# A change to a kernel

A Trainium2 kernel in raw Bass. Each change is traced through the code before it is run; then its result is given, and at the end why.

## The inputs

From the reference program:

~~~python
D_MODEL = 1024
BATCH = 1
SEQ = 512
DEPTH = 2
N_MIXERS = 2
N_RET_LAYERS = (DEPTH + 1) // 2
N_CONV_LAYERS = DEPTH // 2
RET_HEADS = 4
RET_DK = 256
RET_DV = 512
RET_QK = RET_HEADS * RET_DK
RET_V = RET_HEADS * RET_DV
RET_IN = 2 * RET_QK + 2 * RET_V
RET_CHUNK = 128
ROPE_BASE = 10000.0
CONV_WIDTH = 31
MOE_GROUPS = 4
MOE_EXPERTS_PER_GROUP = 8
MOE_EXPERTS = MOE_GROUPS * MOE_EXPERTS_PER_GROUP
MOE_TOPK = 2
MOE_FF = 512
MOE_BLOCK = 128
NORM_EPS = 1e-6
kernel_name = "hybrid_retention_conformer_hmoe"
_drawn_inputs = setup_inputs
def setup_inputs(seed: int = 0) -> dict:
    key = jax.random.key(seed)
    ks = iter(jax.random.split(key, 32))
    D = D_MODEL
    f32 = jnp.float32
    def nrm(shape, scale):
        return jax.random.normal(next(ks), shape, f32) * scale
    x = jax.random.normal(next(ks), (BATCH, SEQ, D), f32)
    offs = jax.random.randint(next(ks), (BATCH, 1), 0, 1024, dtype=jnp.int32)
    positions = (jnp.arange(SEQ, dtype=jnp.int32)[None, :] + offs).astype(jnp.int32)
    return {
        "x": x,
        "positions": positions,
        "norm_mix_g": 1.0 + nrm((DEPTH, D), 0.01),
        "norm_ffn_g": 1.0 + nrm((DEPTH, D), 0.01),
        "ret_w_in": nrm((N_RET_LAYERS, D, RET_IN), D ** -0.5),
        "ret_head_g": 1.0 + nrm((N_RET_LAYERS, RET_V), 0.01),
        "ret_w_out": nrm((N_RET_LAYERS, RET_V, D), RET_V ** -0.5),
        "conv_w_pw1": nrm((N_CONV_LAYERS, D, 2 * D), D ** -0.5),
        "conv_b_pw1": nrm((N_CONV_LAYERS, 2 * D), 0.01),
        "conv_w_dw": nrm((N_CONV_LAYERS, CONV_WIDTH, D), CONV_WIDTH ** -0.5),
        "conv_b_dw": nrm((N_CONV_LAYERS, D), 0.01),
        "conv_ln_g": 1.0 + nrm((N_CONV_LAYERS, D), 0.01),
        "conv_ln_b": nrm((N_CONV_LAYERS, D), 0.01),
        "conv_w_pw2": nrm((N_CONV_LAYERS, D, D), D ** -0.5),
        "conv_b_pw2": nrm((N_CONV_LAYERS, D), 0.01),
        "moe_w_rg": nrm((DEPTH, D, MOE_GROUPS), D ** -0.5),
        "moe_b_rg": nrm((DEPTH, MOE_GROUPS), 0.01),
        "moe_w_re": nrm((DEPTH, D, MOE_EXPERTS), D ** -0.5),
        "moe_b_re": nrm((DEPTH, MOE_EXPERTS), 0.01),
        "moe_w_gate": nrm((DEPTH, MOE_EXPERTS, D, MOE_FF), D ** -0.5),
        "moe_w_up": nrm((DEPTH, MOE_EXPERTS, D, MOE_FF), D ** -0.5),
        "moe_w_down": nrm((DEPTH, MOE_EXPERTS, MOE_FF, D), MOE_FF ** -0.5),
        "final_norm_g": 1.0 + nrm((D,), 0.01),
    }
def setup_inputs(seed=0):
    import zlib
    import numpy as np
    out = dict(_drawn_inputs(seed))
    spreads = {}
    factors = {'ret_head_g': 12.794,
     'conv_b_pw1': 3.908,
     'conv_b_dw': 3.539,
     'conv_ln_g': 33.315,
     'conv_ln_b': 32.31,
     'conv_b_pw2': 21.432,
     'moe_b_rg': 15.118,
     'final_norm_g': 32.057,
     'norm_ffn_g': 5.572,
     'moe_b_re': 4.593}
    for name, (base, spread) in spreads.items():
        noise = np.random.default_rng([zlib.crc32(name.encode()), seed]).standard_normal(out[name].shape)
        drawn = base * np.exp(spread * noise) if base else spread * noise
        out[name] = jnp.asarray(drawn.astype(out[name].dtype))
    for name, factor in factors.items():
        out[name] = (out[name] * factor).astype(out[name].dtype)
    return out
~~~

## The kernel

This version passes the check below. Parts that the changes do not touch are left out, as marked.

~~~python
from contextlib import ExitStack
import numpy as np
import concourse.bass as bass
from concourse import mybir
ALU = mybir.AluOpType
ACT = mybir.ActivationFunctionType
F32 = mybir.dt.float32
I32 = mybir.dt.int32
U32 = mybir.dt.uint32
AX = mybir.AxisListType.X
P = 128
S = 512
D = 1024
NT = S // P
KT = D // P
HEADS, DK, DV = 4, 256, 512
QK, RV = HEADS * DK, HEADS * DV
WIDTH = 31
PAD = WIDTH - 1
NG, NPG = 4, 8
NE = NG * NPG
FF = 512
NL = 2
EPS = 1e-6
BLK = 32
QW = D // 4
NBLK = 64
BIG = 1.0e6
FAR = 1.0e30
SLOT = 4096
NSLOT = 6
C_ID, C_TRI, C_ONE, C_IOTA, C_MOD = 0, 128, 256, 384, 448
C_INV, C_QOFF, C_REV4, C_REV32, C_A, C_TOK = 576, 577, 578, 582, 614, 622
NCONST = 630
G_MIX, G_FFN, G_HEAD, B_PW1, B_DW, LN_G, LN_B, W_DW = 0, 16, 32, 48, 64, 72, 80, 88
NPAR = W_DW + KT * WIDTH
TWO_PI = 6.283185307179586
PI = 3.1415925
ROUND = 12582912.0
TURN = (6.28125, 0.0019350051879882812, 3.0199159819567e-07)
class Link:
    def __init__(self, eng, sem):
        self.eng, self.sem, self.n = eng, sem, 0
    def sent(self, ins):
        ins.then_inc(self.sem, 1)
        self.n = self.n + 1
    def wait(self):
        self.eng.wait_ge(self.sem, self.n)
    def done(self, ins):
        self.sent(ins)
        self.wait()
def program(nc, x_in, pos_in, const_in, decay_in, par_in, w_in, w_out, w_pw1, w_pw2, b_pw2,
            w_router, b_router, w_gate, w_up, w_down, g_final, out):
    with ExitStack() as ctx:
        def sb(name, shape, dt=F32):
            return ctx.enter_context(nc.sbuf_tensor(name, shape, dt))
        def sem(name):
            return ctx.enter_context(nc.semaphore(name))
        def sems(name, n):
            return [sem(f"{name}{i}") for i in range(n)]
        ps = ctx.enter_context(nc.psum_tensor("ps", [P, 8, 512], F32))
        ring = sb("ring", [P, NSLOT, SLOT])
        x = sb("x", [P, NT, D])
        hT = sb("hT", [P, KT, S])
        area_a = sb("area_a", [P, 4096])
        area_b = sb("area_b", [P, KT * (S + PAD)])
        area_c = sb("area_c", [P, 6144])
        trig = sb("trig", [P, 2, S])
        const = sb("const", [P, NCONST])
        par = sb("par", [P, NPAR])
        wr = sb("wr", [P, NL, KT, NG + NE])
        rows = sb("rows", [1, D + NL * (NG + NE)])
        small = sb("small", [P, 64])
        cum = sb("cum", [P, NE + 1], I32)
        idx = sb("idx", [P, 2, NBLK + 1], I32)
        idx_g = sb("idx_g", [P, 1], I32)
        idx_s = sb("idx_s", [P, 1], I32)
        wts = sb("wts", [P, 2, NT])
        hg = sb("hg", [P, QW])
        hgT = sb("hgT", [P, KT, BLK])
        sg_e = sb("sg_e", [P, P])
        a_e = sb("a_e", [P, P])
        aT_e = sb("aT_e", [P, P])
        y_e = sb("y_e", [P, QW])
        ident = const[:, C_ID:C_ID + P]
        tri = const[:, C_TRI:C_TRI + P]
        ones = const[:, C_ONE:C_ONE + P]
        eps = small[:, 0:1]
        ss = small[:, 4:8]
        rt = small[:, 8:12]
        rstd = small[:, 12:16]
        mv = small[:, 16:24]
        stats = small[:, 24:48]
        xn = area_a[:, :].rearrange("p (i d) -> p i d", i=NT)
        sT = area_a[:, 0:2048].rearrange("p (j s) -> p j s", j=NT)
        oT = area_a[:, 2048:4096].rearrange("p (f s) -> p f s", f=NT)
        v = area_b[:, 0:2048].rearrange("p (j s) -> p j s", j=NT)
        sg = area_b[:, 2048:4096].rearrange("p (j s) -> p j s", j=NT)
# ... lines 99 to 104 left out
        sig = area_c[:, 4096:5120].rearrange("p (b s) -> p b s", b=2)
        ytile = [area_a[:, 0:2048], area_a[:, 2048:4096],
                 hT[:, 0:4, :].rearrange("p k s -> p (k s)"), hT[:, 4:8, :].rearrange("p k s -> p (k s)")]
        logits = area_b[:, 0:144].rearrange("p (i e) -> p i e", i=NT)
        le = area_b[:, 144:272].rearrange("p (i e) -> p i e", i=NT)
        eq = area_b[:, 272:400].rearrange("p (i e) -> p i e", i=NT)
        onehot = area_b[:, 400:656]
        before = area_b[:, 656:944]
        work = area_b[:, 944:1200].rearrange("p (j e) -> p j e", j=8)
        group_hot = area_b[:, 1200:1216].rearrange("p (i g) -> p i g", i=NT)
        pick, best, second, gate = (area_b[:, 1216 + 4 * n:1220 + 4 * n] for n in range(4))
        rank, base = area_b[:, 1232:1240], area_b[:, 1240:1248]
        ranki, blki = area_b[:, 1248:1256].bitcast(I32), area_b[:, 1256:1264].bitcast(I32)
        count, blocks, upto = area_b[:, 1264:1296].bitcast(I32), area_b[:, 1296:1328], area_b[:, 1328:1360]
        gfin = area_b[:, 1408:1408 + D]
        slot_hot = area_c[:, 0:1024].rearrange("p (j s) -> p j s", j=8)
        block_hot = area_c[:, 1024:2048].rearrange("p (j b) -> p j b", j=8)
        xn_dram = [nc.dram_tensor(f"xn_dram{l}", [4 * S, QW], F32, kind="Internal").ap() for l in range(NL)]
        y_dram = [nc.dram_tensor(f"y_dram{l}", [8 * S, QW], F32, kind="Internal").ap() for l in range(NL)]
        slot_loaded = sems("slot_loaded", NSLOT)
        x_loaded = sems("x_loaded", NT)
        const_loaded = sem("const_loaded")
        decay_loaded = sem("decay_loaded")
        par_loaded = sem("par_loaded")
        pos_loaded = sem("pos_loaded")
        gfin_loaded = sem("gfin_loaded")
        xn_stored = sems("xn_stored", NL)
        y_loaded = [sems(f"y_loaded{l}_", NT) for l in range(NL)]
        out_stored = sem("out_stored")
        dve_link = sem("dve_link")
        act_link = sem("act_link")
        pool_link = sem("pool_link")
# ... lines 137 to 151 left out
        pw1_mm, sig_ready, u_ready, z_ready, zt_mm, lnroot_ready, lnscale_ready, zn_ready, ztb_mm, zh_ready, \
            pw2_mm, x2_added, pad_zero, dve_conv = (
                sem(n) for n in ("pw1_mm", "sig_ready", "u_ready", "z_ready", "zt_mm", "lnroot_ready",
                                 "lnscale_ready", "zn_ready", "ztb_mm", "zh_ready", "pw2_mm", "x2_added",
                                 "pad_zero", "dve_conv"))
        def both(name):
            return sems(name, NL)
        logit_mm, exp_arg, exp_ready, onehot_ready, rank_mm, cum_ready, spread_ready, idx_mm, idx_ready = (
            both(n) for n in ("logit_mm", "exp_arg", "exp_ready", "onehot_ready", "rank_mm", "cum_ready",
                              "spread_ready", "idx_mm", "idx_ready"))
        scopied = both("scopied")
        gathered, scattered, idx_copied, t1_mm, hgT_ready, gu_mm, silu_ready, act_ready, t2_mm, aT_ready, \
            y_mm, y_ready = (
                both(n) for n in ("gathered", "scattered", "idx_copied", "t1_mm", "hgT_ready", "gu_mm",
                                  "silu_ready", "act_ready", "t2_mm", "aT_ready", "y_mm", "y_ready"))
        after_ret = [128, 64, 64, 64, 0, 0]
        def expert_base(l, s):
            return after_ret[s] + l * (16 * NE // 2 + 16)
        slots_of = [(4, 5, 0), (1, 2, 3)]
        pw1_slot = {0: 4, 2: 5, 1: 0, 3: 1}
# ... lines 172 to 174 left out
        def _(sp):
            def load_columns(s, w, k, lo, n, at=0):
                dst = ring[:, s, 0:k * SLOT // k].rearrange("p (k c) -> p k c", k=k)[:, :, at:at + n]
                sp.dma_start(dst, w[:, bass.ds(lo, n)].rearrange("(k p) c -> p k c", p=P)) \
                    .then_inc(slot_loaded[s], 16)
            def load_rows(s, w, lo, n):
                k = n // P
                dst = ring[:, s, :].rearrange("p (k c) -> p k c", k=k)
                sp.dma_start(dst, w[bass.ds(lo, n), :].rearrange("(k p) c -> p k c", p=P)) \
                    .then_inc(slot_loaded[s], 16)
            def load_head_qk(h):
                load_columns(0, w_in, KT, h * DK, DK)
                load_columns(0, w_in, KT, h * DK + QK, DK, at=DK)
            for i in range(NT):
                sp.dma_start(x[:, i, :], x_in[i * P:(i + 1) * P, :]).then_inc(x_loaded[i], 16)
                if i == 0:
                    sp.dma_start(const[:, :], const_in).then_inc(const_loaded, 16)
            load_head_qk(0)
            sp.dma_start(decay[:, :, :], decay_in.rearrange("h p s -> p h s")).then_inc(decay_loaded, 16)
# ... lines 194 to 215 left out
            for l in range(NL):
# ... lines 217 to 221 left out
                down_l = w_down[l].rearrange("e f d -> (e f) d")
                sp.wait_ge(cum_ready[l], 1)
                if l == 1:
                    sp.dma_start(gfin[:, :], g_final.partition_broadcast(P)).then_inc(gfin_loaded, 16)
                with sp.Fori(1, NE // 2) as pair:
                    for odd in range(2):
                        s_gate, s_up, s_down = slots_of[odd]
                        upto = sp.value_load(cum[0:1, bass.ds(2 * pair + (odd - 1), 1)], min_val=1, max_val=NBLK - 1)
                        e = 2 * pair + odd
                        sp.wait_ge(gu_mm[l], upto)
                        load_rows(s_gate, gate_l, e * D, D)
                        load_rows(s_up, up_l, e * D, D)
                        sp.wait_ge(y_mm[l], upto)
                        load_rows(s_down, down_l, e * FF, FF)
                total = sp.value_load(cum[0:1, NE:NE + 1], min_val=NE, max_val=NBLK - 1)
                last = sp.value_load(cum[0:1, NE - 1:NE], min_val=1, max_val=NBLK - 1)
                if l == 0:
                    sp.wait_ge(gu_mm[l], last)
                    load_columns(pw1_slot[0], w_pw1, KT, 0, 512)
                    load_columns(pw1_slot[2], w_pw1, KT, 1024, 512)
                    sp.wait_ge(y_mm[l], last)
                    load_columns(pw1_slot[1], w_pw1, KT, 512, 512)
                    sp.wait_ge(gu_mm[l], total)
                    load_columns(pw1_slot[3], w_pw1, KT, 1536, 512)
                    load_columns(pw2_slot[0], w_pw2, KT, 0, 512)
                    sp.wait_ge(y_mm[l], total)
                    load_columns(pw2_slot[1], w_pw2, KT, 512, 512)
                sp.wait_ge(scattered[l], 16 * total)
                for i in range(NT):
                    sp.dma_start(ytile[i], y_dram[l].rearrange("(t r) c -> t (r c)", r=8)[i * P:(i + 1) * P, :]) \
                        .then_inc(y_loaded[l][i], 16)
                if l == 0:
                    sp.wait_ge(pw1_mm, 8)
                    load_rows(4, w_gate[1, 0], 0, D)
# ... lines 256 to 268 left out
        def _(pool):
            pool.dma_start(area_b[:, 0:S].bitcast(I32), pos_in.partition_broadcast(P)).then_inc(pos_loaded, 16)
            pool.dma_start(par[:, :], par_in).then_inc(par_loaded, 16)
            pool.dma_start(wr[:, :, :, :], w_router).then_inc(par_loaded, 16)
            pool.dma_start(rows[0:1, 0:D], b_pw2).then_inc(par_loaded, 16)
            pool.dma_start(rows[0:1, D:D + NL * (NG + NE)], b_router).then_inc(par_loaded, 16)
            pool.memset(hg[:, :], 0.0).then_inc(pool_link, 1)
            pool.wait_ge(pool_link, 1)
            gather_bound, scatter_bound = pool.to_reg(4 * S - 1), pool.to_reg(8 * S - 1)
            for l in range(NL):
                def gather(t):
                    pool.tensor_copy(idx_g[:, :], idx[:, 1, bass.ds(t, 1)]).then_inc(idx_copied[l], 1)
                    pool.wait_ge(idx_copied[l], 1 + t)
                    pool.nop(nofuse=True)
                    pool.indirect_dma_start(
                        hg[:, :], None, xn_dram[l], bass.IndirectOffsetOnAxis(ap=idx_g[:, :].bitcast(U32), axis=0),
                        bounds_check=gather_bound, oob_is_err=False).then_inc(gathered[l], 16)
                def scatter(t):
                    pool.tensor_copy(idx_s[:, :], idx[:, 0, bass.ds(t, 1)]).then_inc(scopied[l], 1)
                    pool.wait_ge(scopied[l], 1 + t)
                    pool.wait_ge(y_ready[l], 1 + t)
                    pool.nop(nofuse=True)
                    pool.indirect_dma_start(
                        y_dram[l], bass.IndirectOffsetOnAxis(ap=idx_s[:, :].bitcast(U32), axis=0), y_e[:, :], None,
                        bounds_check=scatter_bound, oob_is_err=False).then_inc(scattered[l], 16)
                pool.wait_ge(idx_ready[l], 1)
                pool.wait_ge(xn_stored[l], 16)
                total = pool.value_load(cum[0:1, NE:NE + 1], min_val=NE, max_val=NBLK - 1)
                gather(0)
                pool.wait_ge(t1_mm[l], 1)
                gather(1)
                with pool.Fori(0, total) as t:
                    pool.wait_ge(t1_mm[l], t + 2)
                    gather(t + 2)
                    scatter(t)
                    pool.wait_ge(scattered[l], 16 * t + 16)
        @block.scalar
        def _(act):
            link = Link(act, act_link)
            def norm_roots(n, x_ready):
                for i in range(NT):
                    x_ready(i)
                    link.done(nc.scalar.activation(xn[:, i, :], x[:, i, :], ACT.Square, accum_out=ss[:, i:i + 1]))
                    nc.scalar.activation(rt[:, i:i + 1], ss[:, i:i + 1], ACT.Sqrt, bias=eps,
                                         scale=1.0 / D).then_inc(root_ready, 1)
            def norm_turned(n, gain):
                for k in range(0, KT, 2):
                    act.wait_ge(hT_mm, KT * n + k + 1)
                    nc.scalar.activation(hT[:, k, :], ps[:, k, :], ACT.Copy,
                                         scale=par[:, gain + k:gain + k + 1]).then_inc(hT_even, 1)
            def expert_blocks(l):
                act.wait_ge(exp_arg[l], 1)
                nc.scalar.activation(small[:, 48:64], small[:, 48:64], ACT.Exp).then_inc(exp_ready[l], 1)
                act.wait_ge(exp_arg[l], 2)
                nc.scalar.activation(small[:, 48:52], small[:, 48:52], ACT.Exp).then_inc(exp_ready[l], 1)
                act.wait_ge(cum_ready[l], 1)
                total = act.value_load(cum[0:1, NE:NE + 1], min_val=NE, max_val=NBLK - 1)
                with act.Fori(0, total) as t:
                    act.wait_ge(gu_mm[l], t + 1)
                    nc.scalar.activation(sg_e[:, :], ps[:, 2, 0:P], ACT.Silu).then_inc(silu_ready[l], 1)
                    act.wait_ge(t2_mm[l], t + 1)
                    nc.scalar.copy(aT_e[:, :], ps[:, 3, 0:P]).then_inc(aT_ready[l], 1)
                    act.wait_ge(y_mm[l], t + 1)
                    nc.scalar.copy(y_e[:, :], ps[:, 4, 0:QW]).then_inc(y_ready[l], 1)
                    act.wait_ge(scattered[l], 16 * t + 16)
            act.wait_ge(const_loaded, 16)
            act.wait_ge(par_loaded, 64)
            act.wait_ge(pad_zero, 1)
            norm_roots(0, lambda i: act.wait_ge(x_loaded[i], 16))
            norm_turned(0, G_MIX)
            act.wait_ge(trig_arg, 1)
            nc.scalar.activation(trig[:, :, :], trig[:, :, :], ACT.Sin).then_inc(trig_ready, 1)
            with act.Fori(0, HEADS) as h:
                for i in range(NT):
                    act.wait_ge(v_mm, 4 * h + (i + 1))
                    nc.scalar.copy(v[:, i, :], ps[:, 4 + i, :]).then_inc(v_ready, 1)
                for i in range(NT):
                    act.wait_ge(g_mm, 4 * h + (i + 1))
# ... lines 347 to 354 left out
                for f in range(NT):
                    act.wait_ge(tr_mm, 4 * h + (f + 1))
                    nc.scalar.activation(oT[:, f, :], ps[:, f, :], ACT.Copy,
                                         scale=par[:, bass.ds(4 * h + (G_HEAD + f), 1)]).then_inc(oT_ready, 1)
                act.wait_ge(out_mm, 8 * h + 8)
            norm_roots(1, lambda i: act.wait_ge(x_added, 8 * (HEADS - 1) + 2 * (i + 1) if i < 2 else 8 * HEADS))
            norm_turned(1, G_FFN)
            expert_blocks(0)
# ... lines 363 to 387 left out
        def _(pe):
            def turn_norm(n):
                for k in range(KT):
                    for i in range(NT):
                        if k == 0:
                            pe.wait_ge(xn_ready, 4 * n + i + 1)
                        last = nc.tensor.transpose(ps[:, k, i * P:(i + 1) * P], xn[:, i, k * P:(k + 1) * P], ident)
                    last.then_inc(hT_mm, 1)
            def wait_norm(n):
                pe.wait_ge(hT_even, 4 * (n + 1))
                pe.wait_ge(hT_odd, 4 * (n + 1))
            def route(l):
                for i in range(NT):
                    at = ps[:, 0, i * 64:i * 64 + NG + NE]
                    for k in range(KT):
                        nc.tensor.matmul(at, hT[:, k, i * P:(i + 1) * P], wr[:, l, k, :], start=(k == 0), stop=False)
                    last = nc.tensor.matmul(at, const[0:1, C_ONE:C_ONE + P],
                                            rows[0:1, D + l * (NG + NE):D + (l + 1) * (NG + NE)],
                                            start=False, stop=True)
                last.then_inc(logit_mm[l], 1)
                pe.wait_ge(onehot_ready[l], 1)
                nc.tensor.matmul(ps[:, 5, 0:8 * NE], tri, onehot[:, :], start=True, stop=False)
                nc.tensor.matmul(ps[:, 5, 0:8 * NE], ones, before[:, 0:8 * NE], start=False, stop=True)
                nc.tensor.matmul(ps[:, 6, 0:NE], ones, before[:, 8 * NE:9 * NE], start=True, stop=True) \
                    .then_inc(rank_mm[l], 1)
                pe.wait_ge(spread_ready[l], 1)
                for j in range(8):
                    last = nc.tensor.matmul(ps[:, 7, 0:P], slot_hot[:, j, :], block_hot[:, j, :],
                                            start=(j == 0), stop=(j == 7))
                last.then_inc(idx_mm[l], 1)
            def turn_block(l, t):
                pe.wait_ge(gathered[l], 16 * t + 16)
                for c in range(2):
                    last = nc.tensor.transpose(ps[:, 1, c * P:(c + 1) * P], hg[:, c * P:(c + 1) * P], ident)
                last.then_inc(t1_mm[l], 1)
            def one_block(l, t, pair, s_gate, s_up, s_down):
                gate_up = ring[:, s_gate:s_gate + 2, :].rearrange("p w (k f) -> p w k f", k=KT)
                down = ring[:, s_down, :].rearrange("p (k d) -> p k d", k=4)
                pe.wait_ge(hgT_ready[l], t + 1)
                for s in (s_gate, s_up):
                    pe.wait_ge(slot_loaded[s], 16 * pair + (expert_base(l, s) + 16))
                for k in range(KT):
                    for g in range(4):
                        last = nc.tensor.matmul(ps[32 * g:32 * g + 32, 2, 0:256], hgT[:, k, :],
                                                gate_up[:, :, k, g * P:(g + 1) * P],
                                                start=(k == 0), stop=(k == KT - 1), tile_position=(0, 32 * g))
                last.then_inc(gu_mm[l], 1)
                turn_block(l, t + 1)
                pe.wait_ge(act_ready[l], t + 1)
                nc.tensor.transpose(ps[:, 3, 0:P], a_e[:, :], ident).then_inc(t2_mm[l], 1)
                pe.wait_ge(aT_ready[l], t + 1)
                pe.wait_ge(slot_loaded[s_down], 16 * pair + (expert_base(l, s_down) + 16))
                for k in range(4):
# ... lines 441 to 445 left out
            def experts(l):
                turn_block(l, 0)
                with pe.Fori(0, NE // 2) as pair:
                    for odd in range(2):
                        slots = slots_of[odd]
                        first = pe.value_load(cum[0:1, bass.ds(2 * pair + odd, 1)], min_val=0, max_val=NBLK - 2)
                        after = pe.value_load(cum[0:1, bass.ds(2 * pair + (odd + 1), 1)], min_val=1, max_val=NBLK - 1)
                        with pe.Fori(first, after) as t:
                            one_block(l, t, pair, *slots)
# ... lines 455 to 537 left out
            for n in range(2):
                s = pw2_slot[n]
                pe.wait_ge(slot_loaded[s], expert_base(1, s))
                for i in range(NT):
# ... lines 542 to 545 left out
                    nc.tensor.matmul(ps[:, m, :], const[0:1, C_ONE:C_ONE + P], rows[0:1, n * 512:(n + 1) * 512],
                                     start=False, stop=True).then_inc(pw2_mm, 1)
            turn_norm(3)
            wait_norm(3)
# ... lines 550 to 552 left out
        def _(dve):
            link = Link(dve, dve_link)
            V = nc.vector
            def scale_norm(n):
                for i in range(NT):
                    dve.wait_ge(root_ready, 4 * n + i + 1)
                    link.done(V.reciprocal(rstd[:, i:i + 1], rt[:, i:i + 1]))
                    if n < 4:
                        V.tensor_scalar(xn[:, i, :], x[:, i, :], rstd[:, i:i + 1], None, ALU.mult) \
                            .then_inc(xn_ready, 1)
                    else:
                        V.scalar_tensor_tensor(out=xn[:, i, :], in0=x[:, i, :], scalar=rstd[:, i:i + 1],
                                               in1=gfin[:, :], op0=ALU.mult, op1=ALU.mult).then_inc(xn_ready, 1)
            def turned_norm(n, gain):
                for k in range(1, KT, 2):
                    dve.wait_ge(hT_mm, KT * n + k + 1)
                    V.tensor_scalar(hT[:, k, :], ps[:, k, :], par[:, gain + k:gain + k + 1], None, ALU.mult) \
                        .then_inc(hT_odd, 1)
            def first_max(l, scores, best, rev, n, oh):
                shape = [P, NT, n]
                link.done(V.tensor_tensor(eq[:, :, 0:n], scores, best.unsqueeze(2).to_broadcast(shape), ALU.is_equal))
                link.done(V.tensor_tensor(eq[:, :, 0:n], eq[:, :, 0:n], rev.unsqueeze(1).to_broadcast(shape), ALU.mult))
                link.done(V.tensor_reduce(pick[:, :], eq[:, :, 0:n], AX, ALU.max))
                link.done(V.tensor_tensor(oh, eq[:, :, 0:n], pick[:, :].unsqueeze(2).to_broadcast(shape), ALU.is_equal))
            def route(l):
# ... lines 578 to 606 left out
                for j in range(8):
                    ins = V.tensor_tensor(before[:, (j + 1) * NE:(j + 2) * NE], before[:, j * NE:(j + 1) * NE],
                                          onehot[:, j * NE:(j + 1) * NE], ALU.add)
                    if j < 7:
                        link.done(ins)
                ins.then_inc(onehot_ready[l], 1)
                dve.wait_ge(exp_ready[l], 2)
                link.done(V.tensor_scalar(second[:, :], small[:, 48:52], 1.0, None, ALU.add))
                link.done(V.reciprocal(second[:, :], second[:, :]))
                link.done(V.tensor_tensor(wts[:, 0, :], second[:, :], gate[:, :], ALU.mult))
                link.done(V.tensor_tensor(wts[:, 1, :], wts[:, 0, :], small[:, 48:52], ALU.mult))
                dve.wait_ge(rank_mm[l], 1)
                link.done(V.tensor_scalar(count[:, :], ps[:, 6, 0:NE], BLK - 1.0, None, ALU.add))
                link.done(V.tensor_single_scalar(count[:, :], count[:, :], 5, ALU.arith_shift_right))
                link.done(V.tensor_scalar(blocks[:, :], count[:, :], 1.0, None, ALU.max))
                link.done(V.tensor_tensor_scan(upto[:, :], blocks[:, :], blocks[:, :], 0.0, ALU.add, ALU.bypass))
                V.tensor_copy(cum[:, 1:NE + 1], upto[:, :]).then_inc(cum_ready[l], 1)
                link.done(V.tensor_tensor(upto[:, :], upto[:, :], blocks[:, :], ALU.subtract))
                rank3 = ps[:, 5, 0:8 * NE].rearrange("p (j e) -> p j e", j=8)
                link.done(V.tensor_tensor(work[:, :, :], rank3, oh, ALU.mult))
                link.done(V.tensor_reduce(rank[:, :], work[:, :, :], AX, ALU.add))
                link.done(V.tensor_tensor(work[:, :, :], oh, upto[:, :].unsqueeze(1).to_broadcast([P, 8, NE]), ALU.mult))
                link.done(V.tensor_reduce(base[:, :], work[:, :, :], AX, ALU.add))
                link.done(V.tensor_copy(ranki[:, :], rank[:, :]))
                link.done(V.tensor_single_scalar(blki[:, :], ranki[:, :], 5, ALU.arith_shift_right))
                link.done(V.tensor_single_scalar(ranki[:, :], ranki[:, :], BLK - 1, ALU.bitwise_and))
                link.done(V.tensor_copy(rank[:, :], ranki[:, :]))
                link.done(V.tensor_tensor(base[:, :], base[:, :], blki[:, :], ALU.add))
                link.sent(V.tensor_tensor(slot_hot[:, :, :],
                                          const[:, C_MOD:C_MOD + P].unsqueeze(1).to_broadcast([P, 8, P]),
                                          rank[:, :].unsqueeze(2).to_broadcast([P, 8, P]), ALU.is_equal))
                link.done(V.tensor_tensor(block_hot[:, :, 0:NBLK],
                                          const[:, C_IOTA:C_IOTA + NBLK].unsqueeze(1).to_broadcast([P, 8, NBLK]),
                                          base[:, :].unsqueeze(2).to_broadcast([P, 8, NBLK]), ALU.is_equal))
                link.done(V.tensor_tensor(block_hot[:, :, NBLK:2 * NBLK], block_hot[:, :, 0:NBLK],
                                          const[:, C_TOK:C_TOK + 8].unsqueeze(2).to_broadcast([P, 8, NBLK]), ALU.mult))
                V.tensor_tensor(block_hot[:, :, 0:NBLK], block_hot[:, :, 0:NBLK],
                                const[:, C_A:C_A + 8].unsqueeze(2).to_broadcast([P, 8, NBLK]), ALU.mult) \
                    .then_inc(spread_ready[l], 1)
                dve.wait_ge(idx_mm[l], 1)
                dve.wait_ge(spread_ready[l], 1)
                table = work[:, 0:4, :].rearrange("p j e -> p (j e)")
                link.done(V.tensor_scalar(table, ps[:, 7, 0:P], 0.0, BIG, ALU.is_equal, ALU.mult))
                link.done(V.tensor_tensor(table, table, ps[:, 7, 0:P], ALU.add))
                V.tensor_scalar(idx[:, :, 0:NBLK], table.rearrange("p (a b) -> p a b", a=2), 4.0, const[:, C_QOFF:C_QOFF + 1],
                                ALU.mult, ALU.add).then_inc(idx_ready[l], 1)
            def turned_block(l, t, gain):
                for c in range(2):
                    ins = V.tensor_tensor(
                        hgT[:, :, :].rearrange("p (q c) s -> p c q s", c=2)[:, c],
                        ps[:, 1, c * P:(c + 1) * P].rearrange("p (q s) -> p q s", q=4),
                        par[:, gain:gain + KT].rearrange("p (q c) -> p c q", c=2)[:, c].unsqueeze(2)
                        .to_broadcast([P, 4, BLK]), ALU.mult)
                ins.then_inc(hgT_ready[l], 1)
            def expert_blocks(l):
                gain = G_FFN + KT * l
                total = dve.value_load(cum[0:1, NE:NE + 1], min_val=NE, max_val=NBLK - 1)
                dve.wait_ge(t1_mm[l], 1)
                turned_block(l, 0, gain)
                with dve.Fori(0, total) as t:
                    dve.wait_ge(silu_ready[l], t + 1)
                    V.tensor_tensor(a_e[:, :], sg_e[:, :], ps[:, 2, P:2 * P], ALU.mult).then_inc(act_ready[l], 1)
                    dve.wait_ge(t1_mm[l], t + 2)
                    dve.wait_ge(gu_mm[l], t + 1)
                    turned_block(l, t + 1, gain)
            def combine(l):
                for i in range(NT):
                    dve.wait_ge(y_loaded[l][i], 16)
                    for k in range(2):
                        ins = V.scalar_tensor_tensor(out=x[:, i, :], in0=ytile[i][:, k * D:(k + 1) * D],
                                                     scalar=wts[:, k, i:i + 1], in1=x[:, i, :],
                                                     op0=ALU.mult, op1=ALU.add)
                        if k == 0:
                            link.done(ins)
                    ins.then_inc(combined, 1)
            V.memset(small[:, 0:4], EPS).then_inc(pad_zero, 1)
            link.done(V.memset(cum[:, 0:1], 0))
            link.done(V.memset(idx[:, :, NBLK:NBLK + 1], int(4 * BIG)))
            dve.wait_ge(const_loaded, 16)
            dve.wait_ge(pos_loaded, 16)
            ang, turns, low, wrap = (tmp[:, n, :] for n in range(4))
            sin, cos = trig[:, 0, :], trig[:, 1, :]
            link.done(V.tensor_copy(ang, area_b[:, 0:S].bitcast(I32)))
            link.done(V.tensor_scalar(ang, ang, const[:, C_INV:C_INV + 1], None, ALU.mult))
            link.done(V.tensor_scalar(turns, ang, 1.0 / TWO_PI, ROUND, ALU.mult, ALU.add))
            link.done(V.tensor_scalar(turns, turns, ROUND, None, ALU.subtract))
            for part in TURN:
                link.done(V.scalar_tensor_tensor(out=ang, in0=turns, scalar=-part, in1=ang, op0=ALU.mult, op1=ALU.add))
            link.done(V.tensor_scalar(low, ang, TWO_PI / 4, None, ALU.add))
            link.done(V.tensor_scalar(wrap, low, PI, -TWO_PI, ALU.is_gt, ALU.mult))
            link.done(V.tensor_tensor(low, low, wrap, ALU.add))
            link.done(V.tensor_scalar(sin, ang, PI, -PI, ALU.min, ALU.max))
            V.tensor_scalar(cos, low, PI, -PI, ALU.min, ALU.max).then_inc(trig_arg, 1)
# ... lines 700 to 704 left out
            with dve.Fori(0, HEADS) as h:
                for n, dst in enumerate((qT, kT)):
# ... lines 707 to 715 left out
                    V.tensor_tensor(dst[:, 0, :], tmp[:, 0, :], tmp[:, 1, :], ALU.subtract).then_inc(rot_ready, 1)
                    V.tensor_tensor(dst[:, 1, :], tmp[:, 2, :], tmp[:, 3, :], ALU.add).then_inc(rot_ready, 1)
                for j in range(NT):
                    dve.wait_ge(sc_mm, 4 * h + (j + 1))
# ... lines 720 to 729 left out
                for m in range(8):
                    i, n = m // 2, m % 2
                    dve.wait_ge(out_mm, 8 * h + (m + 1))
                    V.tensor_tensor(x[:, i, n * 512:(n + 1) * 512], x[:, i, n * 512:(n + 1) * 512], ps[:, m, :],
                                    ALU.add).then_inc(x_added, 1)
            dve.wait_ge(x_added, 8 * HEADS)
            scale_norm(1)
# ... lines 737 to 743 left out
            for pair in range(KT // 2):
                for c in (2 * pair, 2 * pair + 1):
                    dve.wait_ge(sig_ready, c + 1)
                    V.scalar_tensor_tensor(out=uT[:, c, PAD:PAD + S], in0=ps[:, 2 * (c % 4), :],
                                           scalar=par[:, B_PW1 + c:B_PW1 + c + 1], in1=sig[:, c % 2, :],
                                           op0=ALU.add, op1=ALU.mult).then_inc(u_ready, 1)
                dve.wait_ge(u_ready, 2 * pair + 2)
                for k in range(WIDTH):
                    for c in (2 * pair, 2 * pair + 1):
# ... lines 753 to 756 left out
                        else:
                            dve.wait_ge(dve_conv, 2 * (pair * (WIDTH - 1) + k - 1) + c % 2 + 1)
                            ins = V.scalar_tensor_tensor(out=z[:, c, :], in0=uT[:, c, k:k + S], scalar=tap,
                                                         in1=z[:, c, :], op0=ALU.mult, op1=ALU.add)
                        ins.then_inc(dve_conv if k < WIDTH - 1 else z_ready, 1)
            dve.wait_ge(zt_mm, 1)
            for i in range(NT):
# ... lines 764 to 772 left out
            for n in range(2):
                for i in range(NT):
                    dve.wait_ge(pw2_mm, 4 * n + i + 1)
                    V.tensor_tensor(x[:, i, n * 512:(n + 1) * 512], x[:, i, n * 512:(n + 1) * 512],
                                    ps[:, 2 * i + n, :], ALU.add).then_inc(x2_added, 1)
            scale_norm(3)
            turned_norm(3, G_FFN + KT)
# ... lines 780 to 784 left out
_NAMES = ("x_in", "pos_in", "const_in", "decay_in", "par_in", "w_in", "w_out", "w_pw1", "w_pw2", "b_pw2",
# ... lines 786 to 807 left out
def kernel(**inputs):
# ... lines 809 to 811 left out
    const, decay = shape_constants()
    def columns(w):
        return w.reshape(-1, P).T
# ... lines 815 to 829 left out
    aps = [nc.dram_tensor(n, arrays[n].shape, mybir.dt.from_np(arrays[n].dtype), kind="ExternalInput").ap()
           for n in _NAMES]
    out = nc.dram_tensor("out", (S, D), F32, kind="ExternalOutput").ap()
# ... lines 833 to 836 left out
~~~

## The check

Each version is built for the chip and then run in the instruction-level simulator with its race detector on. The run must end, and the outputs must be finite and agree with the reference within bounds. A version can fail by a data race, a semaphore race, a deadlock, NaN or inf, wrong values, a read of memory that it has not written, or a refusal by the build. The simulator fills memory that was never written with NaN and refuses most reads of bytes that still belong to an earlier tile.

## Change 1, to the kernel above

~~~diff
--- before.py
+++ after.py
@@ -24,14 +24,15 @@
 EPS = 1e-6
 BLK = 32
 QW = D // 4
-NBLK = 64
+GRP = 8
+NBLK = 72
 BIG = 1.0e6
 FAR = 1.0e30
 SLOT = 4096
 NSLOT = 6
-C_ID, C_TRI, C_ONE, C_IOTA, C_MOD = 0, 128, 256, 384, 448
-C_INV, C_QOFF, C_REV4, C_REV32, C_A, C_TOK = 576, 577, 578, 582, 614, 622
-NCONST = 630
+C_ID, C_TRI, C_ONE, C_IOTA, C_MOD = 0, 128, 256, 384, 456
+C_INV, C_QOFF, C_REV4, C_REV32, C_A, C_TOK = 584, 585, 586, 590, 622, 630
+NCONST = 638
 G_MIX, G_FFN, G_HEAD, B_PW1, B_DW, LN_G, LN_B, W_DW = 0, 16, 32, 48, 64, 72, 80, 88
 NPAR = W_DW + KT * WIDTH
 TWO_PI = 6.283185307179586
@@ -71,17 +72,16 @@
         wr = sb("wr", [P, NL, KT, NG + NE])
         rows = sb("rows", [1, D + NL * (NG + NE)])
         small = sb("small", [P, 64])
-        cum = sb("cum", [P, NE + 1], I32)
-        idx = sb("idx", [P, 2, NBLK + 1], I32)
-        idx_g = sb("idx_g", [P, 1], I32)
-        idx_s = sb("idx_s", [P, 1], I32)
+        cum = sb("cum", [P, NE + 2], I32)
+        idx = sb("idx", [P, 2, NBLK], I32)
+        idx_g = sb("idx_g", [P, GRP], I32)
+        idx_s = sb("idx_s", [P, GRP], I32)
         wts = sb("wts", [P, 2, NT])
         hg = sb("hg", [P, QW])
         hgT = sb("hgT", [P, KT, BLK])
         sg_e = sb("sg_e", [P, P])
         a_e = sb("a_e", [P, P])
         aT_e = sb("aT_e", [P, P])
-        y_e = sb("y_e", [P, QW])
         ident = const[:, C_ID:C_ID + P]
         tri = const[:, C_TRI:C_TRI + P]
         ones = const[:, C_ONE:C_ONE + P]
@@ -118,7 +118,9 @@
         count, blocks, upto = area_b[:, 1264:1296].bitcast(I32), area_b[:, 1296:1328], area_b[:, 1328:1360]
         gfin = area_b[:, 1408:1408 + D]
         slot_hot = area_c[:, 0:1024].rearrange("p (j s) -> p j s", j=8)
-        block_hot = area_c[:, 1024:2048].rearrange("p (j b) -> p j b", j=8)
+        block_hot = area_c[:, 1024:1024 + 16 * NBLK].rearrange("p (j b) -> p j b", j=8)
+        hg_in = area_a[:, 0:GRP * QW].rearrange("p (b c) -> p b c", b=GRP)
+        y_out = area_c[:, 4096:4096 + GRP * QW].rearrange("p (b c) -> p b c", b=GRP)
         xn_dram = [nc.dram_tensor(f"xn_dram{l}", [4 * S, QW], F32, kind="Internal").ap() for l in range(NL)]
         y_dram = [nc.dram_tensor(f"y_dram{l}", [8 * S, QW], F32, kind="Internal").ap() for l in range(NL)]
         slot_loaded = sems("slot_loaded", NSLOT)
@@ -159,10 +161,12 @@
         logit_mm, exp_arg, exp_ready, onehot_ready, rank_mm, cum_ready, spread_ready, idx_mm, idx_ready = (
             both(n) for n in ("logit_mm", "exp_arg", "exp_ready", "onehot_ready", "rank_mm", "cum_ready",
                               "spread_ready", "idx_mm", "idx_ready"))
-        scopied = both("scopied")
-        gathered, scattered, idx_copied, t1_mm, hgT_ready, gu_mm, silu_ready, act_ready, t2_mm, aT_ready, \
+        gathered = [sems(f"gathered{l}_", GRP) for l in range(NL)]
+        scattered_lo, scattered_hi, rows_in, staged, y_free, rows_out = (
+            both(n) for n in ("scattered_lo", "scattered_hi", "rows_in", "staged", "y_free", "rows_out"))
+        idx_copied, t1_mm, hgT_ready, gu_mm, silu_ready, act_ready, t2_mm, aT_ready, \
             y_mm, y_ready = (
-                both(n) for n in ("gathered", "scattered", "idx_copied", "t1_mm", "hgT_ready", "gu_mm",
+                both(n) for n in ("idx_copied", "t1_mm", "hgT_ready", "gu_mm",
                                   "silu_ready", "act_ready", "t2_mm", "aT_ready", "y_mm", "y_ready"))
         after_ret = [128, 64, 64, 64, 0, 0]
         def expert_base(l, s):
@@ -246,7 +250,7 @@
                     load_columns(pw2_slot[0], w_pw2, KT, 0, 512)
                     sp.wait_ge(y_mm[l], total)
                     load_columns(pw2_slot[1], w_pw2, KT, 512, 512)
-                sp.wait_ge(scattered[l], 16 * total)
+                sp.wait_ge(rows_out[l], 1)
                 for i in range(NT):
                     sp.dma_start(ytile[i], y_dram[l].rearrange("(t r) c -> t (r c)", r=8)[i * P:(i + 1) * P, :]) \
                         .then_inc(y_loaded[l][i], 16)
@@ -272,36 +276,55 @@
             pool.dma_start(wr[:, :, :, :], w_router).then_inc(par_loaded, 16)
             pool.dma_start(rows[0:1, 0:D], b_pw2).then_inc(par_loaded, 16)
             pool.dma_start(rows[0:1, D:D + NL * (NG + NE)], b_router).then_inc(par_loaded, 16)
-            pool.memset(hg[:, :], 0.0).then_inc(pool_link, 1)
-            pool.wait_ge(pool_link, 1)
             gather_bound, scatter_bound = pool.to_reg(4 * S - 1), pool.to_reg(8 * S - 1)
             for l in range(NL):
-                def gather(t):
-                    pool.tensor_copy(idx_g[:, :], idx[:, 1, bass.ds(t, 1)]).then_inc(idx_copied[l], 1)
-                    pool.wait_ge(idx_copied[l], 1 + t)
-                    pool.nop(nofuse=True)
+                def gather(b):
                     pool.indirect_dma_start(
-                        hg[:, :], None, xn_dram[l], bass.IndirectOffsetOnAxis(ap=idx_g[:, :].bitcast(U32), axis=0),
-                        bounds_check=gather_bound, oob_is_err=False).then_inc(gathered[l], 16)
-                def scatter(t):
-                    pool.tensor_copy(idx_s[:, :], idx[:, 0, bass.ds(t, 1)]).then_inc(scopied[l], 1)
-                    pool.wait_ge(scopied[l], 1 + t)
-                    pool.wait_ge(y_ready[l], 1 + t)
-                    pool.nop(nofuse=True)
+                        hg_in[:, b, :], None, xn_dram[l],
+                        bass.IndirectOffsetOnAxis(ap=idx_g[:, b:b + 1].bitcast(U32), axis=0),
+                        bounds_check=gather_bound, oob_is_err=False).then_inc(gathered[l][b], 16)
+                def scatter(b):
                     pool.indirect_dma_start(
-                        y_dram[l], bass.IndirectOffsetOnAxis(ap=idx_s[:, :].bitcast(U32), axis=0), y_e[:, :], None,
-                        bounds_check=scatter_bound, oob_is_err=False).then_inc(scattered[l], 16)
+                        y_dram[l], bass.IndirectOffsetOnAxis(ap=idx_s[:, b:b + 1].bitcast(U32), axis=0),
+                        y_out[:, b, :], None, bounds_check=scatter_bound, oob_is_err=False) \
+                        .then_inc((scattered_lo if b < GRP // 2 else scattered_hi)[l], 16)
                 pool.wait_ge(idx_ready[l], 1)
                 pool.wait_ge(xn_stored[l], 16)
-                total = pool.value_load(cum[0:1, NE:NE + 1], min_val=NE, max_val=NBLK - 1)
-                gather(0)
-                pool.wait_ge(t1_mm[l], 1)
-                gather(1)
-                with pool.Fori(0, total) as t:
-                    pool.wait_ge(t1_mm[l], t + 2)
-                    gather(t + 2)
-                    scatter(t)
-                    pool.wait_ge(scattered[l], 16 * t + 16)
+                pool.tensor_copy(idx_g[:, :], idx[:, 1, 0:GRP]).then_inc(idx_copied[l], 1)
+                pool.wait_ge(idx_copied[l], 1)
+                for b in range(GRP):
+                    gather(b)
+                pool.sem_inc(y_free[l], GRP)
+                for b in range(GRP // 2):
+                    pool.wait_ge(gathered[l][b], 16)
+                    pool.sem_inc(rows_in[l], 1)
+                total = pool.value_load(cum[0:1, NE:NE + 1], min_val=NE, max_val=NBLK - GRP)
+                steps = pool.value_load(cum[0:1, NE + 1:NE + 2], min_val=NE // GRP, max_val=NBLK // GRP - 1)
+                for b in range(GRP):
+                    pool.wait_ge(gathered[l][b], 16)
+                with pool.Fori(0, steps) as g:
+                    pool.tensor_copy(idx_g[:, :], idx[:, 1, bass.ds(GRP * g + GRP, GRP)]).then_inc(idx_copied[l], 1)
+                    pool.tensor_copy(idx_s[:, :], idx[:, 0, bass.ds(GRP * g, GRP)]).then_inc(idx_copied[l], 1)
+                    pool.wait_ge(idx_copied[l], 2 * g + 3)
+                    for b in range(GRP):
+                        ahead = (b + GRP // 2) % GRP
+                        pool.wait_ge(gathered[l][ahead], 16 * g + (16 if ahead > b else 32))
+                        pool.sem_inc(rows_in[l], 1)
+                        pool.wait_ge(staged[l], GRP * g + (b + 1))
+                        pool.nop(nofuse=True)
+                        gather(b)
+                        pool.wait_ge(y_ready[l], GRP * g + (b + 1))
+                        pool.nop(nofuse=True)
+                        scatter(b)
+                        if b == GRP - 2:
+                            pool.wait_ge(scattered_lo[l], 8 * GRP * g + 8 * GRP)
+                            pool.sem_inc(y_free[l], GRP // 2)
+                    pool.wait_ge(scattered_hi[l], 8 * GRP * g + 8 * GRP)
+                    pool.sem_inc(y_free[l], GRP // 2)
+                    for b in range(GRP):
+                        pool.wait_ge(gathered[l][b], 16 * g + 32)
+                pool.wait_ge(staged[l], total + 2)
+                pool.sem_inc(rows_out[l], 1)
         @block.scalar
         def _(act):
             link = Link(act, act_link)
@@ -329,8 +352,11 @@
                     act.wait_ge(t2_mm[l], t + 1)
                     nc.scalar.copy(aT_e[:, :], ps[:, 3, 0:P]).then_inc(aT_ready[l], 1)
                     act.wait_ge(y_mm[l], t + 1)
-                    nc.scalar.copy(y_e[:, :], ps[:, 4, 0:QW]).then_inc(y_ready[l], 1)
-                    act.wait_ge(scattered[l], 16 * t + 16)
+                    act.wait_ge(y_free[l], t + 1)
+                    nc.scalar.copy(area_c[:, bass.ds((t % GRP) * QW + 4096, QW)], ps[:, 4, 0:QW]) \
+                        .then_inc(y_ready[l], 1)
+                act.wait_ge(y_ready[l], total)
+                act.sem_inc(y_ready[l], GRP)
             act.wait_ge(const_loaded, 16)
             act.wait_ge(par_loaded, 64)
             act.wait_ge(pad_zero, 1)
@@ -412,11 +438,11 @@
                     .then_inc(rank_mm[l], 1)
                 pe.wait_ge(spread_ready[l], 1)
                 for j in range(8):
-                    last = nc.tensor.matmul(ps[:, 7, 0:P], slot_hot[:, j, :], block_hot[:, j, :],
+                    last = nc.tensor.matmul(ps[:, 7, 0:2 * NBLK], slot_hot[:, j, :], block_hot[:, j, :],
                                             start=(j == 0), stop=(j == 7))
                 last.then_inc(idx_mm[l], 1)
             def turn_block(l, t):
-                pe.wait_ge(gathered[l], 16 * t + 16)
+                pe.wait_ge(staged[l], t + 1)
                 for c in range(2):
                     last = nc.tensor.transpose(ps[:, 1, c * P:(c + 1) * P], hg[:, c * P:(c + 1) * P], ident)
                 last.then_inc(t1_mm[l], 1)
@@ -620,7 +646,10 @@
                 link.done(V.tensor_single_scalar(count[:, :], count[:, :], 5, ALU.arith_shift_right))
                 link.done(V.tensor_scalar(blocks[:, :], count[:, :], 1.0, None, ALU.max))
                 link.done(V.tensor_tensor_scan(upto[:, :], blocks[:, :], blocks[:, :], 0.0, ALU.add, ALU.bypass))
-                V.tensor_copy(cum[:, 1:NE + 1], upto[:, :]).then_inc(cum_ready[l], 1)
+                link.sent(V.tensor_copy(cum[:, 1:NE + 1], upto[:, :]))
+                link.done(V.tensor_scalar(count[:, 0:1], upto[:, NE - 1:NE], GRP - 1.0, None, ALU.add))
+                V.tensor_single_scalar(cum[:, NE + 1:NE + 2], count[:, 0:1], 3, ALU.arith_shift_right) \
+                    .then_inc(cum_ready[l], 1)
                 link.done(V.tensor_tensor(upto[:, :], upto[:, :], blocks[:, :], ALU.subtract))
                 rank3 = ps[:, 5, 0:8 * NE].rearrange("p (j e) -> p j e", j=8)
                 link.done(V.tensor_tensor(work[:, :, :], rank3, oh, ALU.mult))
@@ -645,10 +674,10 @@
                     .then_inc(spread_ready[l], 1)
                 dve.wait_ge(idx_mm[l], 1)
                 dve.wait_ge(spread_ready[l], 1)
-                table = work[:, 0:4, :].rearrange("p j e -> p (j e)")
-                link.done(V.tensor_scalar(table, ps[:, 7, 0:P], 0.0, BIG, ALU.is_equal, ALU.mult))
-                link.done(V.tensor_tensor(table, table, ps[:, 7, 0:P], ALU.add))
-                V.tensor_scalar(idx[:, :, 0:NBLK], table.rearrange("p (a b) -> p a b", a=2), 4.0, const[:, C_QOFF:C_QOFF + 1],
+                table = before[:, 0:2 * NBLK]
+                link.done(V.tensor_scalar(table, ps[:, 7, 0:2 * NBLK], 0.0, BIG, ALU.is_equal, ALU.mult))
+                link.done(V.tensor_tensor(table, table, ps[:, 7, 0:2 * NBLK], ALU.add))
+                V.tensor_scalar(idx[:, :, :], table.rearrange("p (a b) -> p a b", a=2), 4.0, const[:, C_QOFF:C_QOFF + 1],
                                 ALU.mult, ALU.add).then_inc(idx_ready[l], 1)
             def turned_block(l, t, gain):
                 for c in range(2):
@@ -658,17 +687,25 @@
                         par[:, gain:gain + KT].rearrange("p (q c) -> p c q", c=2)[:, c].unsqueeze(2)
                         .to_broadcast([P, 4, BLK]), ALU.mult)
                 ins.then_inc(hgT_ready[l], 1)
+            def stage(l, t):
+                dve.wait_ge(rows_in[l], t + 1)
+                V.tensor_copy(hg[:, :], area_a[:, bass.ds((t % GRP) * QW, QW)]).then_inc(staged[l], 1)
             def expert_blocks(l):
                 gain = G_FFN + KT * l
                 total = dve.value_load(cum[0:1, NE:NE + 1], min_val=NE, max_val=NBLK - 1)
+                stage(l, 0)
                 dve.wait_ge(t1_mm[l], 1)
                 turned_block(l, 0, gain)
+                stage(l, 1)
                 with dve.Fori(0, total) as t:
                     dve.wait_ge(silu_ready[l], t + 1)
                     V.tensor_tensor(a_e[:, :], sg_e[:, :], ps[:, 2, P:2 * P], ALU.mult).then_inc(act_ready[l], 1)
                     dve.wait_ge(t1_mm[l], t + 2)
                     dve.wait_ge(gu_mm[l], t + 1)
                     turned_block(l, t + 1, gain)
+                    stage(l, t + 2)
+                dve.wait_ge(staged[l], total + 2)
+                dve.sem_inc(staged[l], GRP)
             def combine(l):
                 for i in range(NT):
                     dve.wait_ge(y_loaded[l][i], 16)
@@ -681,7 +718,6 @@
                     ins.then_inc(combined, 1)
             V.memset(small[:, 0:4], EPS).then_inc(pad_zero, 1)
             link.done(V.memset(cum[:, 0:1], 0))
-            link.done(V.memset(idx[:, :, NBLK:NBLK + 1], int(4 * BIG)))
             dve.wait_ge(const_loaded, 16)
             dve.wait_ge(pos_loaded, 16)
             ang, turns, low, wrap = (tmp[:, n, :] for n in range(4))
~~~

### Trace

1. The diff, in order.
- `NBLK` 64→72, new `GRP = 8`, constant columns moved, `NCONST` 638.
- `cum` gets column NE+1, `idx` loses its spare column, `idx_g` and `idx_s` become 8 wide, `y_e` goes.
- `block_hot` is area_c 1024:2176, `hg_in` area_a 0:2048, `y_out` area_c 4096:6144.
- `gathered` becomes 8 semaphores per layer. `scattered` is split lo/hi; `rows_in`, `staged`, `y_free`, `rows_out` are new.
- SP waits `rows_out`. Pool is rewritten in groups of 8.
- ACT writes a rotating y slot. PE waits `staged` and writes 144 columns of bank 7.
- DVE computes the group count, builds the table in `before`, and copies rows into `hg` by `stage`.
- The `hg` memset and the spare-column memset go.

2. Constants. IOTA 384+72=456; MOD 456+128=584; INV 584, QOFF 585, REV4 586..589, REV32 590..621, A 622..629, TOK 630..637. These tile 638 exactly. The filling code in `shape_constants` is left out, so whether it follows `NBLK` is not shown.

3. Shapes. `block_hot` has 16·72=1152 columns, split into 8 rows of 144. The matmul output is 144 fp32, 576 bytes of a 2 KiB bank. `table` takes 144 of `before`'s 288 columns, area_b 656:800, and ends before `gfin` at 1408. PE's reads of `before` end by `rank_mm`, which DVE waits for. Each table instruction has one PSUM input. `idx[:, :, :]` is [P,2,72] on both sides. Rewriting of the zero part of `before` for layer 1 lies in left-out lines; `uT` covers the same bytes between layers.

4. Range. Blocks total at most 63 (1024 assignments, at least one block per expert), at least 32. Steps = (total+7)>>3, so 4..8. The last prefetch at g=7 reads columns 64..71, inside 72. Columns with no block hold 0 in the PSUM table, become BIG, then about 4e6, beyond either bound, so those rows are skipped. The removed spare column is thus replaced by computed ones.

5. `cum`. `link.sent` of the copy and `link.done` of `count[:, 0:1]` wait for both. The shift into column NE+1 carries `cum_ready`. Does Pool, which waits only `idx_ready`, see that column? The increment comes from a much later DVE instruction; the Trainium skill page on TensorE gives VectorE a strict FIFO queue, and the many `link.done` waits between retire the write. This closes.

6. Gathers, first trip. Copy 1 gives `idx_copied`=1, eight gathers are issued, `y_free`=8, `rows_in`=4 after blocks 0..3 land, then all eight are awaited before `idx_g` is rewritten. At g=0 the copies bring `idx_copied` to 3 and the wait is 2·0+3=3. b=0: ahead=4, wait 16; `rows_in`=5. b=4: ahead=0, wait 32, which the gather issued at b=0 meets. At g=3, b=5: ahead=1, wait 80 = 16 + 4·16. The group ends with all at 16g+32, so `idx_g` is free again. Each slot has one gather in flight on its own semaphore.

7. Is `hg_in` overwritten early? `gather(b)` follows `staged >= 8g+b+1`, the copy of block 8g+b out of slot b. `stage(t)` reads slot t%8 after `rows_in >= t+1`, and value n means block n-1 has landed. The order holds.

8. `hg` itself: `stage(t+2)` follows `t1_mm >= t+2`, the transpose of block t+1. `stage(1)` follows `t1_mm >= 1`. PE's `turn_block(t+1)` needs `staged` t+2, which was issued at trip t-1. Bank 1 is rewritten only after `hgT_ready >= t+1`. Both directions are covered.

9. Unwritten rows. With the memset gone, what do empty slots hold? `hg_in` lies in area_a, where norm writes all of `xn` before each layer's gathers. Skipped rows keep finite `xn` or older rows. The xn store is awaited by `xn_stored`, and PE's transposes precede `logit_mm`, hence `idx_ready`. No NaN reaches the identity transpose.

10. y side. ACT waits `y_free >= t+1`: trips 0..7 use the initial 8. After b=6 of g=0, `scattered_lo` ≥64 gives 12, after hi gives 16. Trip 8 needs 9 and writes slot 0, whose scatter is in lo. Four scatters share lo, but the wait is for the full 4·16 and no next-group scatter is issued before it. `idx_s` is rewritten after both halves are complete.

11. Removed ACT wait on `scattered`: does bank 4 lose protection? PE's y matmul of t+1 follows `aT_ready` t+2, raised by an ACT copy issued after the y copy of t. ScalarE is strict FIFO by the same skill page, and `turned_block` already signals two DVE writes by its last increment. The lines inside the k loop are left out. `sg_e` is covered by `act_ready` through `gu_mm`, `aT_e` by `y_mm`. Closed on in-order completion.

12. Last group, total=33: steps=5, Pool waits `staged` and `y_ready` up to 40. DVE makes 35 copies, waits 35, adds 8, giving 43; ACT reaches 33, waits, adds 8, giving 41. Both suffice. The extra increments follow all real ones, so a wait of 35 or below cannot be met by them in place of a copy. Tail scatters use slots written in earlier groups, since total≥32, with all indices out of bounds.
For total=40, `stage(41)` needs `rows_in` 42, reached at g=4, b=5: 4+32+6=42. Pool gets there after `y_ready` 37, which needs only `staged` 38. No cycle.

13. `rows_out` follows every scatter, every gather and `staged >= total+2`, so SP's `ytile[0]` load over `hg_in` and its read of `y_dram` are ordered. `sig` overlaps `y_out`, but is written only after combine.

14. Scatters now overlap: are two writes to `y_dram` unordered? Up to four or more are in flight. Each token-choice-quarter has its own row and each appears in one block, so bytes are disjoint. A detector that takes the whole tensor as written would object; the Trainium skill does not say.

15. Legality. Pool touches SBUF only. `(t % GRP) * QW + 4096` tops out at 5888, ending at 6144. Whether `%` and `sem_inc` build is not settled by the lines. The first gather follows an immediate wait without the `nop`; in the loop, where wait values are registers, the `nop` stays. SBUF shrinks, as the removed `y_e` outweighs the added columns; 22 semaphores are added in net terms.

16. Weighing. No certain fault was found. The riskiest new access is the slot-reusing gather into `hg_in`, closed by `pool.wait_ge(staged[l], GRP * g + (b + 1))`. Residual risks are overlapping scatters under the race detector and unseen constant filling. The forecast is a pass.

Verdict before the run: it passes the check (chance of passing: 75 in 100).

### Result

The version passed the check.

## Why change 1 passed

A near version failed with a data race:

~~~text
RaceCondition: Single-core race (core 0)
WRITE(area_a) without proper synchronization with prior op READ(area_a) which is DVE instruction #993, but this WRITE is only synchronized with DVE instructions through #990. The current op is SDMA packets on HWDGE queue of SP (qSPDynamicHW) engines 0,1,2,3,4,5,6,7,8,9,10,11,12,13,14,15 (#231 on engine 0).
Prior Instruction I-3367 : DVE TensorCopy out=[dt.float32@hg_set:[[256, 128], [1, 256]]] in=[dt.float32@area_a_set:R[DVE_tmp_3374][[4096, 128], [1, 256]]]  update:S[staged1]++1
[cut]
~~~

From that version to this one:

~~~diff
--- before.py
+++ after.py
@@ -163,6 +163,6 @@
                               "spread_ready", "idx_mm", "idx_ready"))
         gathered = [sems(f"gathered{l}_", GRP) for l in range(NL)]
-        scattered_lo, scattered_hi, rows_in, staged, y_free = (
-            both(n) for n in ("scattered_lo", "scattered_hi", "rows_in", "staged", "y_free"))
+        scattered_lo, scattered_hi, rows_in, staged, y_free, rows_out = (
+            both(n) for n in ("scattered_lo", "scattered_hi", "rows_in", "staged", "y_free", "rows_out"))
         idx_copied, t1_mm, hgT_ready, gu_mm, silu_ready, act_ready, t2_mm, aT_ready, \
             y_mm, y_ready = (
@@ -251,7 +251,5 @@
                     sp.wait_ge(y_mm[l], total)
                     load_columns(pw2_slot[1], w_pw2, KT, 512, 512)
-                steps = sp.value_load(cum[0:1, NE + 1:NE + 2], min_val=NE // GRP, max_val=NBLK // GRP - 1)
-                sp.wait_ge(scattered_lo[l], 8 * GRP * steps)
-                sp.wait_ge(scattered_hi[l], 8 * GRP * steps)
+                sp.wait_ge(rows_out[l], 1)
                 for i in range(NT):
                     sp.dma_start(ytile[i], y_dram[l].rearrange("(t r) c -> t (r c)", r=8)[i * P:(i + 1) * P, :]) \
@@ -301,4 +299,5 @@
                     pool.wait_ge(gathered[l][b], 16)
                     pool.sem_inc(rows_in[l], 1)
+                total = pool.value_load(cum[0:1, NE:NE + 1], min_val=NE, max_val=NBLK - GRP)
                 steps = pool.value_load(cum[0:1, NE + 1:NE + 2], min_val=NE // GRP, max_val=NBLK // GRP - 1)
                 for b in range(GRP):
@@ -325,4 +324,6 @@
                     for b in range(GRP):
                         pool.wait_ge(gathered[l][b], 16 * g + 32)
+                pool.wait_ge(staged[l], total + 2)
+                pool.sem_inc(rows_out[l], 1)
         @block.scalar
         def _(act):
~~~

The most fragile place is the tail of a layer. `ytile[0]` is `area_a[:, 0:2048]`, the bytes of `hg_in`, and SP loads over it while DVE may still run its last copy into `hg`. DVE stages `total + 2` blocks. Just before that load, the near version had SP wait only on `scattered_lo` and `scattered_hi`. Those waits reach DVE through Pool's waits, which stop at `8 * steps` for both `staged` and `y_ready`. If `total` is 0 or 7 modulo 8, `8 * steps` is at most `total + 1`, so `stage(l, total + 1)` is outside the chain.

The message fits this: DVE #993 is a copy from `area_a` to `hg` that increments `staged1`, and SP is ordered only through #990. Each trip prints four DVE compute instructions: multiply, two `turned_block` writes, copy. So #990 is likely the last multiply, reached through `act_ready`, and #993 the last copy. The value of `total` is not printed.

This version has `pool.wait_ge(staged[l], total + 2)`, then `pool.sem_inc(rows_out[l], 1)`, and SP waits on `rows_out`. DVE's extra `GRP` increments come after its own wait for `total + 2`, so they cannot stand in for a copy. The deciding rule, from the message, is that a write must be synchronized with the prior read of its bytes. Whether a chip would ever lose that copy was not run.

The trace in hindsight. The forecast was right. Step 13 decided it: `rows_out` follows `staged >= total+2`, so the `ytile[0]` load is ordered behind the last read of `hg_in`. Step 12 supports it with the recounted 35 copies, 43 after DVE's extra 8, and 41 on ACT.



Step 16 named the gather into `hg_in` as riskiest; the near run broke at the SP load instead. The pass settles, for this build and checker, the overlapping scatters of step 14, and `%` and `sem_inc` of step 15. Steps 2, 3, 9, 11 and 13 leaned in part on left-out lines: constant filling, the zero part of `before` and the `xn` store, the k loop, and the later use of `sig`.

To carry over. When rows are staged through a buffer that a later DMA reuses, count the reader's prefetch trips past the last block, and check that the DMA's wait covers the last copy for every remainder of the total modulo the group size.
